# A change to a kernel

A Trainium2 kernel in Tile. Each change is traced through the code before it is run; then its result is given, and at the end why.

## The inputs

From the reference program:

~~~python
D_MODEL = 1024
BATCH = 1
SEQ = 512
DEPTH = 2
HEAD_DIM = 64
D_MIX = D_MODEL
DN_HEADS = 6
DN_WIDTH = DN_HEADS * HEAD_DIM
FX_HEADS = 6
FX_WIDTH = FX_HEADS * HEAD_DIM
POOL_GROUPS = 4
POOL_WIDTH = D_MIX - DN_WIDTH - FX_WIDTH
POOL_GROUP_DIM = POOL_WIDTH // POOL_GROUPS
POOL_WINDOWS = (2, 4, 8, 16)
CONV_WIDTH = 4
DN_CHUNK = 64
FX_BLOCK = 128
D_FF = 2816
N_EXPERTS = 8
TOP_K = 2
D_FF_EXPERT = 1536
N_DENSE = (DEPTH + 1) // 2
N_MOE = DEPTH // 2
EPS = 1e-6
N_IN = 4 * DN_WIDTH + 2 * DN_HEADS + 3 * FX_WIDTH + FX_HEADS + POOL_WIDTH
F32 = jnp.float32
DEPTH_2 = 1
CHUNK = 64
N_MEM = 256
A_HEADS = 8
A_HEAD_DIM = 64
A_WIDTH = A_HEADS * A_HEAD_DIM
DECAY_LORA = 64
AAA_LORA = 64
GATE_LORA = 128
LNX_EPS = 64e-5
B_BLOCKS = 8
B_WIDTH = 512
B_BLOCK_DIM = B_WIDTH // B_BLOCKS
B_CONV = 4
LRU_C = 8.0
X_HEADS = 4
X_HEAD_DIM = D_MODEL // X_HEADS
FFN_CONV = 3
NORM_EPS = 1e-6
RWKV_COLS = 3 * A_WIDTH + DECAY_LORA + AAA_LORA + GATE_LORA
_drawn_inputs = setup_inputs
def setup_inputs(seed=0):
    out = dict(first_inputs(seed))
    for name, value in second_inputs(seed + 1).items():
        if name != "x":
            out[name + "_2"] = value
    return out
def setup_inputs(seed=0):
    import zlib
    import numpy as np
    out = dict(_drawn_inputs(seed))
    spreads = {}
    factors = {'fx_qnorm': 3.849,
     'fx_knorm': 3.444,
     'b_in_2': 2.725,
     'k_k_2': 8.0,
     'k_a_2': 3.254,
     'lnx_g_2': 4.09,
     'lnx_b_2': 8.0,
     'conv_b_b_2': 3.892,
     'b_rg_a_2': 8.0,
     'b_rg_x_2': 8.0,
     'norm_x_g_2': 8.0,
     'norm_mem_g_2': 7.849,
     'ffn_conv_b_2': 33.618,
     'norm_ffn_g_2': 8.0}
    for name, (base, spread) in spreads.items():
        noise = np.random.default_rng([zlib.crc32(name.encode()), seed]).standard_normal(out[name].shape)
        drawn = base * np.exp(spread * noise) if base else spread * noise
        out[name] = __import__('jax').numpy.asarray(drawn.astype(out[name].dtype))
    for name, factor in factors.items():
        out[name] = (out[name] * factor).astype(out[name].dtype)
    return out
~~~

## The kernel

This version passes the check below. Parts that the changes do not touch are left out, as marked.

~~~python
import numpy as np
from contextlib import ExitStack
import concourse.bass as bass
import concourse.tile as tile
import concourse.bacc as bacc
from concourse import mybir
from concourse.bass_utils import run_bass_kernel_spmd
F32 = mybir.dt.float32
F32R = mybir.dt.float32r
I32 = mybir.dt.int32
U32 = mybir.dt.uint32
AF = mybir.ActivationFunctionType
ALU = mybir.AluOpType
AX = mybir.AxisListType.X
PSUM = bass.MemoryType.PSUM
DRAM = bass.MemoryType.DRAM
D, T, NM = 1024, 512, 256
DFF, DFE, NE = 2816, 1536, 8
CAP, CB = 160, 128
NEG = -1.0e30
EPS = 1e-6
EG = ((0, 8), (8, 12))
FG = ((0, 8), (8, 16), (16, 22))
def _blk(w, m=128):
    k, n = w.shape
    return np.ascontiguousarray(w.reshape(k // 128, 128, n // m, m).transpose(2, 1, 0, 3))
def _col(v):
    return np.ascontiguousarray(np.asarray(v).reshape(-1, 128).T)
def _consts():
    p = np.arange(128)
    c = {}
    c["ident"] = np.eye(128)
    same = (p[:, None] // 64) == (p[None, :] // 64)
    c["tri64"] = same & (p[:, None] <= p[None, :])
# ... lines 35 to 63 left out
CO, CA = _consts()
class Pack:
    def __init__(self):
        self.off, self.cols, self.n = {}, [], 0
    def add(self, name, a):
        a = np.asarray(a)
        assert a.shape[0] == 128 and a.ndim == 2, (name, a.shape)
        self.off[name] = (self.n, a.shape[1])
        self.n += a.shape[1]
        self.cols.append(a)
    def done(self):
        return np.ascontiguousarray(np.concatenate(self.cols, 1))
def prep_mixer(i, l, out, pk):
    w = np.asarray(i["w_in"])[l]
    qkvz, a, b, fx, f, pl = (w[:, :1536], w[:, 1536:1542], w[:, 1542:1548], w[:, 1548:2700],
                             w[:, 2700:2706], w[:, 2706:])
    out[f"wq{l}"] = _blk(np.concatenate([qkvz, pl], 1))
    fv = np.concatenate([fx[:, 768:], a, b, f], 1)
    fk4 = lambda m: np.ascontiguousarray(m.reshape(2, 4, 128, m.shape[1]).transpose(0, 2, 1, 3))
    fk = lambda m: np.ascontiguousarray(m.reshape(4, 2, 128, m.shape[1]).transpose(0, 2, 1, 3))
    out[f"wfv{l}"] = fk(fv)
    out[f"wfx{l}"] = np.stack([fk4(np.concatenate([fx[:, 128 * j:128 * j + 128],
                                                   fx[:, 384 + 128 * j:512 + 128 * j]], 1)) for j in range(3)])
    wo = np.asarray(i["w_out"])[l]
    out[f"wo_a{l}"] = _blk(wo[384:])
    out[f"wo_b{l}"] = _blk(wo[:384])
    P = f"L{l}."
    pk.add(P + "n1", _col(np.asarray(i["norm1"])[l]))
# ... lines 92 to 95 left out
    pk.add(P + "on", np.tile(np.asarray(i["dn_onorm"])[l], 2)[:, None])
# ... lines 97 to 104 left out
def prep_ffn0(i, out):
    out["f_gu"] = np.ascontiguousarray(np.stack([_blk(np.asarray(i["ffn_gate"])[0]),
                                                 _blk(np.asarray(i["ffn_up"])[0])], 1))
    dn = np.asarray(i["ffn_down"])[0]
    for g, (a, b) in enumerate(FG):
        out[f"f_dn{g}"] = _blk(dn[a * 128:b * 128])
def prep_moe(i, out):
    g, u, d = (np.asarray(i["moe_" + n])[0] for n in ("gate", "up", "down"))
    out["e_gu"] = np.ascontiguousarray(np.stack([np.stack([_blk(g[e]), _blk(u[e])], 1) for e in range(NE)]))
    for k, (a, b) in enumerate(EG):
        out[f"e_dn{k}"] = np.ascontiguousarray(np.stack([_blk(d[e][a * 128:b * 128]) for e in range(NE)]))
    gu = np.stack([g.reshape(NE, 8, 128, 2, 768), u.reshape(NE, 8, 128, 2, 768)], 4)
    out["s_gu"] = np.ascontiguousarray(gu.transpose(0, 3, 1, 2, 4, 5)).reshape(NE, 2, 8, 128, 1536)
    out["s_dn"] = np.ascontiguousarray(d.reshape(NE, 12, 128, D))
    out["router"] = np.ascontiguousarray(np.asarray(i["router"])[0].reshape(8, 128, NE).transpose(1, 0, 2))
def prep_b2(i, out, pk):
    g = lambda n: np.asarray(i[n + "_2"])[0]
    P = "B."
# ... lines 123 to 152 left out
def now(g):
    try:
        while True:
            next(g)
    except StopIteration as e:
        return e.value
# ... lines 159 to 161 left out
    def __init__(self, banks):
        self.t, self.n, self.q = 0.0, 0, []
        self.banks = {k: [0.0] * v for k, v in banks.items()}
        self.ev = {}
    def event(self, *k):
        return self.ev.setdefault(k, Event())
    def set(self, lat, *k):
        self.event(*k).t = self.t + lat
    def rel(self, tag, lat=1.0):
        self.banks.setdefault(tag, []).append(self.t + lat)
    def add(self, gen, rank=0):
        self.n += 1
        self.q.append([rank, self.n, gen, 0.0])
    def _ready(self, f):
        w = f[3]
        if isinstance(w, Event):
            return w.t
        if isinstance(w, str):
            b = self.banks[w]
            return min(b) if b else None
        return w
# ... lines 183 to 200 left out
    def __init__(self, nc):
        self.nc, self.F = nc, None
    def _cost(self, r):
        n = int(np.prod(r.shape[1:]))
        if self.F:
            self.F.t += max(n * (4 if r.dtype == F32 else 1) / 2400.0, 0.054)
    def matmul(self, o, l, r, **k):
        self._cost(r)
        return self.nc.tensor.matmul(o, l, r, **k)
    def transpose(self, o, a, i):
        self._cost(i)
        return self.nc.tensor.transpose(o, a, i)
class Net:
    def __init__(self, tc, es, A, po):
        self.tc, self.nc, self.A, self.po = tc, tc.nc, A, po
        self.pe = Tensor(tc.nc)
        self.F = Fibers({})
        pool = lambda n, b, **k: es.enter_context(tc.tile_pool(name=n, bufs=b, **k))
        self.C = pool("c", 1)
        self.W = pool("w", 2)
        self.P = pool("p", 2, space=PSUM)
        self.D = pool("d", 1, space=DRAM)
        nc = self.nc
        self.cst = self.C.tile([128, CA.shape[1]], F32, name="cst")
        nc.scalar.dma_start(self.cst, A["consts"])
        self.epst = {}
    def load_x(self, src):
        self.X = []
        for c in range(8):
            x = self.t("X", "h")
            self.nc.sync.dma_start(x, src[:, c])
            self.X.append(x)
    def spill_x(self):
        d = self.D.tile([128, 8, T], F32, name="xd", tag="xd", bufs=2)
        for c in range(8):
            self.nc.gpsimd.dma_start(d[:, c], self.X[c])
        return d
    def after(self, later, earlier):
        self.tc.add_manual_dep(later.ins, earlier.ins.name,
                               mybir.DependencyInfo(mybir.DependencyClass.NoSync, mybir.DependencyReason.DATA),
                               reason="order")
    def const(self, n):
        o, w = CO[n]
        return self.cst[:, o:o + w]
    def p(self, n, c=None):
        o, w = self.po[n]
        return self.par[:, o:o + w] if c is None else self.par[:, o + c:o + c + 1]
    def bias(self, v):
        if v not in self.epst:
            t = self.C.tile([128, 1], F32, name=f"eps{len(self.epst)}")
            self.nc.vector.memset(t, v)
            self.epst[v] = t
        return self.epst[v]
    def scope(self, bufs):
        self.BUFS = bufs
        es = ExitStack()
        self.M = es.enter_context(self.tc.tile_pool(name="m", bufs=1))
        a = self.A["params2" if "SV" in bufs else "params1"]
        self.par = self.M.tile([128, a.shape[1]], F32, name="par")
        self.nc.scalar.dma_start(self.par, a)
        return es
    B1 = {"x": 16, "h": 16, "z": 8, "t": 5, "u": 3, "g": 4, "q": 6, "B": 2}
    BM = {"h": 8, "t": 3, "u": 3, "rw": 4, "wh": 2, "wl": 2, "xa": 2, "xb": 2, "xh": 2, "xl": 2, "xs": 2,
          "hid": 2, "sg": 2, "hs": 2, "th": 2, "tl": 2, "tsec": 2, "y": 2, "ys": 1}
    B2 = {"x": 16, "h": 12, "t": 5, "u": 3, "q": 6, "MQ": 4, "G": 4, "SV": 1}
    def t(self, name, tag="t", shape=(128, T), dt=F32, bufs=None):
        return self.M.tile(list(shape), dt, name=name, tag=tag, bufs=bufs or self.BUFS.get(tag, 1))
    def sm(self, name, n):
        return self.M.tile([128, n], F32, name=name, tag="s_" + name, bufs=1)
    def ps(self, name="pm", shape=(128, T)):
        return self.P.tile(list(shape), F32, name=name, tag=name, bufs={"pm": 2, "pf": 3, "px": 3}[name])
    def split(self, src, name, tag="x", scale=None):
        nc = self.nc
        hi = self.t(name + "h", tag, dt=F32R)
        lo = self.t(name + "l", {"h": "z"}.get(tag, tag), dt=F32R)
        if scale is None:
            nc.scalar.activation(hi, src, AF.Copy)
            nc.vector.tensor_tensor(lo, src, hi.bitcast(F32), op=ALU.subtract)
        else:
            nc.scalar.activation(hi, src, AF.Copy, scale=scale)
            nc.vector.scalar_tensor_tensor(lo, src, scale, hi.bitcast(F32), op0=ALU.mult, op1=ALU.subtract)
        return hi, lo
    def split2(self, src, hi, lo):
        self.nc.scalar.activation(hi, src, AF.Copy)
        self.nc.vector.tensor_tensor(lo, src, hi.bitcast(F32), op=ALU.subtract)
        return hi, lo
    def hid_tiles(self, n):
        if "SV" not in self.BUFS:
            return [(self.t("hidh", "h", dt=F32R), self.t("hidl", "z", dt=F32R)) for _ in range(n)]
        lo = self.t("hidl", "SV", (128, 8, T), F32R)
        hi = [self.t("hidh", "G", (128, 4, T), F32R) for _ in range(2)]
        return [(hi[k // 4][:, k % 4], lo[:, k]) for k in range(n)]
    def wload(self, src, dims, eng=None):
        nc = self.nc
        n = int(np.prod(dims))
        raw = self.W.tile([128, 1024], F32, name="raw")[:, :n]
        hi = self.W.tile([128, 1024], F32R, name="whi")[:, :n]
        nc.sync.dma_start(raw, src)
        nc.scalar.activation(hi, raw, AF.Copy)
        lo = self.W.tile([128, 1024], F32R, name="wlo")[:, :n]
# ... lines 301 to 306 left out
    def acc(self, ps, ops, first=True, last=True, skip=False):
        n = len(ops)
        for j, (l, r) in enumerate(ops):
            self.pe.matmul(ps, l, r, start=first and j == 0, stop=last and j == n - 1,
                                  skip_group_check=skip)
    def mm3(self, ps, trip, first=True, last=True):
        ops = []
        for (wh, wl, ah, al) in trip:
            ops += [(wh, ah), (wh, al), (wl, ah)]
        self.acc(ps, ops, first, last)
    def lin(self, ps, w, acts, first=True, last=True):
        self.mm3(ps, [(w[0][:, k], w[1][:, k], a[0], a[1]) for k, a in enumerate(acts)], first, last)
    def norm_split(self, g):
        nc = self.nc
        acc = self.t("nacc")
        acts = []
        for c in range(8):
            acts.append(self.split(self.X[c], "xs", "x", g[:, c:c + 1]))
            if c == 0:
                nc.scalar.activation(acc, self.X[c], AF.Square)
            else:
                sq = self.t("nsq")
                nc.scalar.activation(sq, self.X[c], AF.Square)
                nc.vector.tensor_tensor(acc, acc, sq, op=ALU.add)
        return acts, acc
    def rstd(self, acc, n=D, eps=EPS, tag="pm"):
        return now(self.rstd_(acc, n, eps, tag))
    def rstd_(self, acc, n=D, eps=EPS, tag="px", done=lambda r: None):
        nc = self.nc
        w = acc.shape[-1] // 128
        yield tag
        ps = self.ps(tag)
        for i in range(w):
            self.pe.matmul(ps[:, i:i + 1], acc[:, 128 * i:128 * i + 128], self.const("ones")[:, 0:1],
                           start=True, stop=True)
        r = self.C.tile([128, 4], F32, name="rtm", tag="rtm", bufs=2)[:, :w]
        nc.scalar.activation(r, ps[:, :w], AF.Sqrt, scale=1.0 / n, bias=self.bias(eps))
        nc.vector.reciprocal(r, r)
        self.F.rel(tag, 0.8)
        done(r)
        dg = self.t("rdg")[:, :128 * w]
        for i in range(w):
            nc.vector.tensor_scalar(dg[:, 128 * i:128 * i + 128], self.const("ident"), r[:, i:i + 1], None,
                                    op0=ALU.mult)
        yield 3.0
        yield tag
        pb = self.ps(tag)[:, :128 * w]
        self.pe.matmul(pb, self.const("ones"), dg, start=True, stop=True)
        R = self.t("Rbc", "R", bufs=1)[:, :128 * w]
        nc.scalar.activation(R, pb, AF.Copy)
        self.F.rel(tag, 1.0)
        return R, r
    def tinv(self, nj, B):
        nc, c32 = self.nc, self.const
        NU = 8 * nj
# ... lines 362 to 376 left out
        for i in range(1, 16):
            pr = self.t("ipr")[:, :2 * i * i].rearrange("p (t k j) -> p t k j", t=2, k=i)
            A_ = lv(Lt, i * 32, [[528, 2], [0, i], [1, i]])
            T_ = lv(Tl, 0, [[528, 2], [1, i], [32, i]])
# ... lines 381 to 388 left out
        F = self.F
        yield 16.0
        for j in range(nj):
            yield "px"
            psY = self.ps("px", (128, 8, 32))
# ... lines 394 to 398 left out
            Y = self.t("Y5", shape=(128, 8, 32), tag="t")
# ... lines 400 to 404 left out
            psT = self.ps("px", (128, 2, 8, 32))
# ... lines 406 to 416 left out
        for j in range(nj):
            yield "px"
            psY = self.ps("px", (128, 8, 32))
# ... lines 420 to 423 left out
            Y = self.t("Y6", shape=(128, 8, 32), tag="t")
# ... lines 425 to 430 left out
            psU = self.ps("px", (128, 8, 32))
# ... lines 432 to 443 left out
    def tok_T(self, src, shift=0):
        nc = self.nc
        ps = self.ps("px", (128, 8, 64))
        idt = self.const("ident")
        for c in range(8):
            for q in (0, 64):
                o = (q + shift) % 128
                self.pe.matmul(ps[o:o + 64, c], src[q:q + 64, 64 * c:64 * c + 64], idt[q:q + 64, q:q + 64],
                                 start=True, stop=True)
        return ps
# ... lines 454 to 458 left out
        nc.scalar.activation(e, ab, AF.Exp, scale=-1.0)
        nc.vector.tensor_scalar(u, e, 1.0, None, op0=ALU.add)
        nc.scalar.activation(l, u, AF.Ln)
        nc.vector.tensor_scalar(d, u, -1.0, None, op0=ALU.add)
        nc.vector.tensor_tensor(d, e, d, op=ALU.subtract)
        nc.vector.reciprocal(u, u)
        nc.vector.tensor_tensor(d, d, u, op=ALU.mult)
        nc.vector.tensor_tensor(l, l, d, op=ALU.add)
        nc.vector.scalar_tensor_tensor(l, z, 0.0, l, op0=ALU.max, op1=ALU.add)
        return l
    def tm_group(self, src, kb, w, acts, outs, shared=False, eng=None):
        nb = 8 // kb
        for b in range(nb):
            hi, lo = self.wload(src[b], (kb, w), eng)
            for n in range(len(outs)):
                ns = slice(128 * n, 128 * n + 128)
                ops = []
                for kk in range(kb):
                    ah, al = acts[kb * b + kk]
                    ops += [(ah[:, ns], hi[:, kk]), (ah[:, ns], lo[:, kk]), (al[:, ns], hi[:, kk])]
                self.acc(outs[n], ops, b == 0 and not (shared and n % 2), b == nb - 1, shared)
    def stream(self, specs):
        specs, ahead = iter(specs), []
        def load():
            for a in specs:
                ahead.append(self.wload(*a))
                break
        def get():
            w = ahead.pop(0)
            load()
            return w
        load()
        return get
    def glin(self, ps, w, acts, first=True, last=True):
        n = len(acts)
        for k, a in enumerate(acts):
            self.mm3(ps, [(w[0][:, k], w[1][:, k], a[0], a[1])], first and k == 0, last and k == n - 1)
            yield 0
    def mixer(self, l):
        nc, A, L = self.nc, self.A, f"L{l}."
        F = self.F = self.pe.F = Fibers({"pm": 2, "pf": 3, "px": 3})
        on, done, rel = F.event, F.set, F.rel
        acts, acc = self.norm_split(self.p(L + "n1"))
        xd = self.spill_x()
        ident, bones, tri64 = self.const("ident"), self.const("bones"), self.const("tri64")
        g = {}
        cx = lambda a: a.rearrange("p (c x) -> p c x", c=8)
        tt, ts, stt, act = (nc.vector.tensor_tensor, nc.vector.tensor_scalar, nc.vector.scalar_tensor_tensor,
                            nc.scalar.activation)
        s24 = lambda n: self.sm(n, 24).rearrange("p (j c) -> p j c", j=3)
        bc = lambda a: a[:, :, None].to_broadcast([128, 8, 64])
        bx = lambda a: a[:, None, :].to_broadcast([128, 8, 64])
        flat = lambda a: a.rearrange("p k m -> p (k m)")
        fv = self.t("fv", "fv", (128, 4, 384), bufs=1)
        gt = self.sm("gt", 72).rearrange("p (n g) -> p n g", n=4)
        rk, br, ekd, lst, hb, nbe, qe, ssk, oss = (s24(n) for n in ("rk", "br", "ekd", "lst", "hb", "nbe", "qe", "ssk",
                                                                   "oss"))
        ssqt = self.sm("ssqt", 24).rearrange("p (j n h) -> p j n h", j=3, n=4)
        nck = self.sm("nck", 24).rearrange("p (n h) -> p n h", n=4)
        fg = self.sm("fg", 2)
        ts(fg[:, 0:1], self.p(L + "fq"), 0.125, None, op0=ALU.mult)
        nc.vector.memset(fg[64:128, 0:1], 1.0)
        nc.vector.tensor_copy(fg[:, 1:2], self.p(L + "fk"))
        hon = self.sm("hon", 1)
        ts(hon, self.p(L + "on"), 0.5, None, op0=ALU.mult)
        idr, car = self.causal_r()
        tri_x = self.state_tri()
        kF, KQ, kT, qd, MQ = ([None] * 3 for _ in range(5))
        BV = self.t("BV", "B", (128, 3, 8, 64))
        oT = self.t("oT", "B", (128, 3, 8, 64))
        xt, fo, zs, py, dn = [None] * 3, [None] * 3, [], [], []
        def silu2(y, out, tag="t"):
            th = self.t("th", tag)
            act(th, y, AF.Tanh, scale=0.5)
            if len(out.shape) == 3:
                th, y = cx(th), cx(y)
            stt(out, th, 1.0, y, op0=ALU.add, op1=ALU.mult)
        def conv(m, ps, out):
            raw, y = self.t("raw"), self.t("cy")
            tt(raw, ps, g["R"], op=ALU.mult)
            act(y, raw, AF.Copy, scale=self.p(L + "cv3", m))
            for s in range(1, 4):
                stt(y[:, s:], raw[:, :T - s], self.p(L + f"cv{3 - s}", m), y[:, s:], op0=ALU.mult, op1=ALU.add)
            silu2(y, out)
        def rstd():
            yield on("acc")
            def got(r):
                g["rT"] = r
                done(1.5, "rT")
            g["R"], _ = yield from self.rstd_(acc, done=got)
            done(1.0, "R")
        def dense():
            wq, wfv, wfx = A[f"wq{l}"], A[f"wfv{l}"], A[f"wfx{l}"]
            pool = nc.gpsimd
            specs = [(flat(wfv[b]), (2, 402)) for b in range(4)]
            order = [3, 4, 5, 0, 1, 2, 6, 7, 8]
            specs += [(flat(wq[m]), (8, 128), pool) for m in order]
            specs += [(flat(wfx[j, b]), (4, 256), pool) for j in range(3) for b in range(2)]
            specs += [(flat(wq[m]), (8, 128), pool) for m in (12, 13, 9, 10, 11)]
            specs += [(flat(A[f"wo_a{l}"][m]), (5, 128)) for m in range(8)]
            specs += [(flat(A[f"wo_b{l}"][m]), (3, 128)) for m in range(8)]
            get = self.stream(specs)
            pv = []
            for tag in ("pf", "pf", "pf", "px"):
                yield tag
                pv.append(self.ps(tag)[:, :402])
            yield from self.tm(2, get, acts, pv, at=lambda b, n: (b, n) == (3, 0) and done(1.5, "acc"))
            g["pv"] = pv
            done(0.2, "pv")
            for m in order:
                yield "pm"
                ps = self.ps("pm")
                yield from self.glin(ps, get(), acts)
                yield on("R")
                if m < 3:
                    KQ[m] = self.t("KQ", "q", (128, 8, 2, 64))
                    conv(m, ps, KQ[m][:, :, 1, :])
                else:
                    k = self.t("kF" if m < 6 else "vF", "h")
                    conv(m, ps, k)
                    if m < 6:
                        kF[m - 3] = k
                    else:
# ... lines 582 to 584 left out
            for j in range(3):
                tag = ("pm", "pf", "pm")[j]
                pq = []
                for _ in range(2):
                    yield tag
                    pq.append(self.ps(tag, (128, 2, 2, 2, 64)))
                yield from self.tm(4, get, acts, [pq[n // 2][:, n % 2].rearrange("p s h d -> p (s h d)")
                                                  for n in range(4)], True)
                xt[j] = x = self.t("fxt", "fxt", (128, 4, 2, 2, 65), bufs=3)
                ms = self.t("fms", "fms", (128, 4, 2, 2), bufs=3)
                for n in range(4):
# ... lines 596 to 601 left out
                    nc.vector.tensor_reduce(ms[:, n], sq, axis=AX, op=ALU.add)
                act(ms, ms, AF.Sqrt, scale=1.0 / 64, bias=self.bias(EPS))
                nc.vector.reciprocal(ms, ms)
                for n in range(4):
# ... lines 606 to 610 left out
            for j in range(2):
                yield "pm"
                ps = self.ps("pm")
                yield from self.glin(ps, get(), acts)
                x = self.t("pxx", "u")
                tt(x, ps, g["R"], op=ALU.mult)
# ... lines 617 to 620 left out
            for j in range(3):
                yield "pm"
                ps = self.ps("pm")
                yield from self.glin(ps, get(), acts)
                raw = self.t("zraw", "u")
                tt(raw, ps, g["R"], op=ALU.mult)
# ... lines 627 to 647 left out
            for a in (cat, dn):
                if a is dn:
                    yield on("dn")
                for m in range(8):
                    yield "pm"
                    ps = self.ps("pm")
                    yield from self.glin(ps, get(), a)
                    tt(self.X[m], self.X[m], ps, op=ALU.add)
                    rel("pm", 0.9)
        def to_h(psg, qi, lm, src):
            for cc in range(2):
                for hh in range(2):
                    r, o = slice(64 * cc, 64 * cc + 64), slice(64 * hh, 64 * hh + 64)
                    self.pe.matmul(psg[o, qi, :, cc::2], lm[:, r], src(hh), start=True, stop=True)
        def gates():
            yield on("rT")
            yield on("pv")
            for n in range(4):
                ts(gt[:, n], g["pv"][n][:, 384:402], g["rT"][:, n:n + 1], None, op0=ALU.mult)
                act(fv[:, n], g["pv"][n][:, :384], AF.Copy, scale=g["rT"][:, n:n + 1])
                rel(("pf", "pf", "pf", "px")[n], 0.8 + 0.5 * n)
# ... lines 669 to 671 left out
            tt(z[:, :, 6:12], gt[:, :, 12:18], gb[:, None, 6:12].to_broadcast([128, 4, 6]), op=ALU.add)
            ts(z[:, :, 6:12], z[:, :, 6:12], -1.0, None, op0=ALU.mult)
            sp = self.softplus(z.rearrange("p n g -> p (n g)"), 48, "gs").rearrange("p (n g) -> p n g", n=4)
            ea = self.sm("ea", 6)
# ... lines 676 to 678 left out
            act(gq[:, 1], gt[:, :, 6:12], AF.Tanh, scale=0.5)
            ts(gq[:, 1], gq[:, 1], 0.5, 0.5, op0=ALU.mult, op1=ALU.add)
            pre = self.sm("fpre", 24).rearrange("p (n h) -> p n h", n=4)
            nc.vector.memset(pre[:, 0], 0.0)
# ... lines 683 to 686 left out
            psg = self.ps("px", (128, 4, 3, 8))
            for qi, (lm, s) in enumerate(((ident, 0), (tri64, 0), (bones, 0), (ident, 1))):
                to_h(psg, qi, lm, lambda hh: gq[:, s, :, hh::2].rearrange("p n j -> p j n"))
            gh = self.sm("gh", 96).rearrange("p (q j c) -> p q j c", q=4, j=3)
            nc.vector.tensor_copy(gh, psg)
# ... lines 692 to 699 left out
            psc = self.ps("px", (128, 4, 6))
# ... lines 701 to 704 left out
        def keys():
# ... lines 706 to 716 left out
            b_h = g["b"]
            act(rk, ssk, AF.Sqrt, bias=self.bias(4 * EPS))
            nc.vector.reciprocal(rk, rk)
            tt(br, b_h, rk, op=ALU.mult)
# ... lines 721 to 731 left out
                psG = self.ps("px", (128, 8, 64))
# ... lines 733 to 743 left out
        def intra():
            for j in range(3):
# ... lines 746 to 751 left out
                psB = self.ps("px", (128, 8, 64))
# ... lines 753 to 759 left out
                ssq = self.ps("px", (128, 4, 2))
                for n in range(4):
                    self.pe.matmul(ssq[:, n], sq[:, 128 * n:128 * n + 128], self.const("hsel"), start=True, stop=True)
                nc.vector.tensor_copy(ssqt[:, j], ssq)
                rel("px", 0.5)
                yield on("dd", j)
                qd[j] = e = self.t("qd", "h")
                nc.gpsimd.tensor_tensor(cx(e), KQ[j][:, :, 1, :], cx(g["eG", j]), op=ALU.mult)
                MQ[j] = mq = self.t("MQ", "q", (128, 8, 2, 64))
                for half in range(2):
                    yield "px"
                    psM = self.ps("px", (128, 4, 2, 64))
                    for c4 in range(4):
                        c = 4 * half + c4
                        for q in (0, 64):
                            self.pe.matmul(psM[q:q + 64, c4], kF[j][q:q + 64, 64 * c:64 * c + 64],
                                           KQ[j][q:q + 64, c], start=True, stop=True)
                    s4 = slice(4 * half, 4 * half + 4)
                    tt(mq[:, s4], psM, cx(g["dd", j])[:, s4, None, :].to_broadcast([128, 4, 2, 64]), op=ALU.mult)
                    rel("px", 1.0)
            Bm = lambda j, r, c, s: MQ[j][r, c, 0, s]
            Bm.halves = (slice(0, 128),)
            yield 1.0
            g["U"] = yield from self.tinv(3, Bm)
            done(0.8, "U")
        def values():
            for j in range(3):
                yield on("rk")
                yield on("c", 6 + j)
                yield "px"
                psV = self.tok_T(g["v", j])
                tt(BV[:, j], psV, bc(hb[:, j]), op=ALU.mult)
                rel("px", 0.9)
            psq_t = yield "px"
            psq = self.ps("px", (128, 1, 3, 8))
            to_h(psq, 0, ident, lambda hh: ssqt[:, :, :, hh])
            ts(qe, psq[:, 0], 64.0 * EPS, 256.0 * EPS * EPS, op0=ALU.mult, op1=ALU.add)
            rel("px", 0.5)
            done(0.5, "BV")
        def scan():
            yield on("U")
            yield on("BV")
            U, S = g["U"], None
            sc = lambda n, t, b: self.t(n, t, (128, 3, 64), bufs=b)
            w = lambda a, c: a[:, :, c:c + 1].to_broadcast([128, 3, 64])
            for c in range(8):
                cs = slice(64 * c, 64 * c + 64)
                if c == 0:
                    Xc = BV[:, :, 0]
                else:
                    yield "px"
                    psX = self.ps("px", (128, 3, 64))
                    for j in range(3):
                        for q in (0, 64):
                            self.pe.matmul(psX[q:q + 64, j], kF[j][q:q + 64, cs], S[q:q + 64, j],
                                           start=True, stop=True)
                    Xc = sc("Xc", "sc", 1)
                    tt(Xc, psX, w(nbe, c), op=ALU.mult)
                    tt(Xc, Xc, BV[:, :, c], op=ALU.add)
# ... lines 819 to 821 left out
                psV = self.ps("px", (128, 3, 64))
# ... lines 823 to 834 left out
                    psS = self.ps("px", (128, 3, 64))
# ... lines 836 to 848 left out
                psO = self.ps("px", (128, 3, 64))
# ... lines 850 to 857 left out
                S = Sn
            done(0.0, "scan")
            for j in range(3):
                sq = self.t("hsq")
                act(cx(sq), oT[:, j], AF.Square)
                nc.vector.tensor_reduce(oss[:, j], cx(sq), axis=AX, op=ALU.add)
            stt(oss, oss, 1.0 / 64, qe, op0=ALU.mult, op1=ALU.add)
            act(oss, oss, AF.Sqrt)
            nc.vector.reciprocal(oss, oss)
            yield 4.0
            yield on("z")
            for j in range(3):
# ... lines 870 to 872 left out
                ps = self.ps("px", (128, 8, 64))
                for c in range(8):
                    for q in (0, 64):
                        r = slice(q, q + 64)
                        self.pe.matmul(ps[r, c], oT[r, j, c], ident[r, r], start=True, stop=True)
                o = self.t("on")
                stt(cx(o), ps, hon, cx(zs[j]), op0=ALU.mult, op1=ALU.mult)
# ... lines 880 to 883 left out
        def heads():
            yield on("U")
            for h in range(6):
                j, hh = h // 2, h % 2
                yield on("xt", j)
                if h > 1:
                    yield on("S", h - 2, 3)
                fs[h] = []
                for s in range(2):
                    yield "pf"
                    ps = self.ps("pf")
                    for n in range(4):
                        self.pe.transpose(ps[0:65, 128 * n:128 * n + 128], xt[j][:, n, s, hh], ident)
                    f = self.t("fF", "g")
                    act(f[0:65], ps[0:65], AF.Copy, scale=fg[0:65, s:s + 1])
# ... lines 899 to 901 left out
        def attend(k):
            for u in range(k, 24, 3):
                h, i = u // 4, u % 4
                j, hh = h // 2, h % 2
                yield on("fs", h)
                if u:
                    yield on("S", (u - 1) // 4, (u - 1) % 4)
                if (hh, i) == (0, 0):
                    fo[j] = self.t("fo", "z")
                q, kk = fs[h]
                N = 128 * (i + 1)
# ... lines 913 to 919 left out
                P = self.t("fP", "q", (128, 2, T))[:, 0]
                act(P[:, :N], ps[:, :N], AF.Exp, bias=nm[:, 0:1], accum_out=nm[:, 1:2])
                nc.vector.reciprocal(nm[:, 2:3], nm[:, 1:2])
                ts(P[:, :N], P[:, :N], nm[:, 2:3], None, op0=ALU.mult)
                yield 1.6 + 0.4 * (i + 1)
                for jj in range(i + 1):
                    self.pe.transpose(ps[:, 128 * jj:128 * jj + 128], P[:, 128 * jj:128 * jj + 128], ident)
                act(P[:, :N], ps[:, :N], AF.Copy)
                yield 0.4 + 0.12 * (i + 1)
                r = slice(64 * hh, 64 * hh + 64)
                for jj in range(i + 1):
                    self.pe.matmul(ps[r, 0:128], fv[:, jj, 64 * h:64 * h + 64],
                                   P[:, 128 * jj:128 * jj + 128], start=jj == 0, stop=jj == i)
                act(fo[j][r, 128 * i:N], ps[r, 0:128], AF.Copy)
                rel("pf", 0.5)
                if (hh, i) == (1, 3):
                    done(0.5, "fo", j)
        for rank, gen in enumerate((rstd(), gates(), scan(), intra(), keys(), decay(), values())):
# ... lines 938 to 944 left out
        self.pe.F = None
    def tm(self, kb, get, acts, outs, shared=False, at=lambda b, n: None):
        nb = 8 // kb
        for b in range(nb):
            hi, lo = get()
            for n in range(len(outs)):
                ns = slice(128 * n, 128 * n + 128)
# ... lines 952 to 958 left out
    def state_tri(self):
        if not hasattr(self, "_trix"):
            nc = self.nc
            t = self.M.tile([128, 2, 64], F32, name="trix", bufs=1)
            for k, n in enumerate(("tri64", "ident")):
                m = self.const(n)
                nc.vector.tensor_tensor(t[:, k], m[:, 0:64], m[:, 64:128], op=ALU.add)
            self._trix = (t[:, 0], t[:, 1])
        return self._trix
# ... lines 968 to 986 left out
    def causal_r(self):
        if not hasattr(self, "_cr"):
            t = self.M.tile([128, 2, 128], F32R, name="car", bufs=1)
            self.nc.vector.tensor_copy(t[:, 0], self.const("ident"))
            self.nc.vector.tensor_copy(t[:, 1], self.const("causal"))
            self._cr = (t[:, 0], t[:, 1])
        return self._cr
    def swiglu(self, f, pg, pu, R):
        nc = self.nc
        tg, tu, sg = self.t("tg"), self.t("tu"), self.t("sg")
        nc.vector.tensor_tensor(tg, pg, R, op=ALU.mult)
        nc.scalar.activation(sg, tg, AF.Silu)
        nc.vector.tensor_tensor(tu, pu, R, op=ALU.mult)
        nc.vector.tensor_tensor(tu, tu, sg, op=ALU.mult)
        return tu
    def ffn(self, gu, dns, g, groups, act=None):
        nc = self.nc
        acts, acc = self.norm_split(g)
        R = None
        for gi, (a, b) in enumerate(groups):
            hid = []
            hs = self.hid_tiles(b - a)
            for f in range(a, b):
                pp = []
                for s in range(2):
# ... lines 1012 to 1015 left out
                    if R is None:
                        R, _ = self.rstd(acc)
# ... lines 1018 to 1024 left out
    def mix2(self):
        nc, A = self.nc, self.A
        ident, bones = self.const("ident"), self.const("bones")
        acts, acc = self.norm_split(self.p("B.n1"))
        xd = self.spill_x()
# ... lines 1030 to 1032 left out
        hv = (slice(0, 64), slice(64, 128))
        stt, ts, tt, act = (nc.vector.scalar_tensor_tensor, nc.vector.tensor_scalar, nc.vector.tensor_tensor,
                            nc.scalar.activation)
        M_, A_, S_ = ALU.mult, ALU.add, ALU.subtract
        def proj(m):
            w = self.wload(wi[m].rearrange("p k m -> p (k m)"), (8, 128))
            ps = self.ps("pm")
            self.lin(ps, w, acts)
            if "R" not in st:
                st["R"] = self.rstd(acc)[0]
            return ps
        def scaled(m):
            ps = proj(m)
            o = self.t("pr", "u")
            tt(o, ps, st["R"], op=M_)
            return o
        small, used = self.M.tile([128, 112], F32, name="b2small", bufs=1), [0]
        def pc(n, w):
            used[0] += w
            return small[:, used[0] - w:used[0]]
        omu, mub = pc("omu", 14), pc("mub", 14)
        ts(omu, self.p("B.mu"), -1.0, 1.0, op0=M_, op1=A_)
        tt(mub, self.p("B.mu"), self.p("B.bi")[:, 0:14], op=M_)
        hw0, ha0, hka, oka, hga, hgx = (pc(n, 4) for n in ("hw0", "ha0", "hka", "oka", "hga", "hgx"))
        for o, n in ((hw0, "w0"), (ha0, "a0"), (hka, "ka"), (hga, "ga"), (hgx, "gx")):
            ts(o, self.p("B." + n), 0.5, None, op0=M_)
        ts(oka, hka, -1.0, 1.0, op0=M_, op1=A_)
        hbi = pc("hbi", 16)
        ts(hbi, self.p("B.bi")[:, 22:38], 0.5, None, op0=M_)
        def shifted(m, o):
            pr = scaled(m)
            act(o, pr, AF.Identity, scale=omu[:, m:m + 1], bias=self.p("B.bi", m))
            stt(o[:, 1:], pr[:, :-1], self.p("B.mu", m), o[:, 1:], op0=M_, op1=A_)
            tt(o[:, 0:1], o[:, 0:1], mub[:, m:m + 1], op=S_)
            return o
        rg = self.t("rg", "lw", (128, 2, 4, 64))
        nc.scalar.dma_start(rg, A["b_rg"])
        c1, mc1, cb2 = pc("c1", 4), pc("mc1", 4), pc("cb2", 4)
        ts(c1, self.p("B.lam"), -1.0, None, op0=M_)
        spl = self.softplus(c1, 4, "lr")
        ts(c1, spl, 4.0, None, op0=M_)
        ts(mc1, spl, -4.0, None, op0=M_)
        tt(cb2, self.p("B.cw3"), self.p("B.bi")[:, 14:18], op=M_)
        tt(cb2, cb2, self.p("B.cb"), op=A_)
# ... lines 1077 to 1084 left out
            psg = [self.ps("px"), self.ps("px")]
# ... lines 1086 to 1110 left out
        md = self.D.tile([128, 8, T], F32, name="md")
# ... lines 1112 to 1134 left out
        act(pg, pg, AF.Tanh, scale=0.5)
        ts(pg, pg, 0.5, 0.5, op0=M_, op1=A_)
        rr = self.t("rr", "R2")
        act(rr, ssq, AF.Sqrt)
        ts(rr, rr, 1e-12, None, op0=ALU.max)
        nc.vector.reciprocal(rr, rr)
        G, MQ, bkT = [], [], []
        SV = self.t("SV", "SV", (128, 8, 2, 4, 64))
        LC = pc("LC", 32).rearrange("p (j c) -> p j c", j=4)
# ... lines 1144 to 1146 left out
        vd = self.D.tile([128, 4, T], F32, name="vd")
        m2 = self.const("m2").rearrange("p (y i) -> p y i", y=2)[:, None].to_broadcast([128, 4, 2, 64])
        q2 = lambda n: self.t(n, "q", (128, 2, T))
        for j in range(4):
            rv = q2("rv")
            r, v = shifted(j, rv[:, 0]), shifted(8 + j, rv[:, 1])
            psW, psA = self.ps("px"), self.ps("px")
# ... lines 1154 to 1158 left out
            act(ta, psA, AF.Tanh, scale=0.5, bias=ha0[:, j:j + 1])
            ts(s1, s1, 1.0, None, op0=A_)
            nc.vector.tensor_tensor_scan(sc, cm, s1, 0.0, M_, A_)
            EE = q2("EE")
# ... lines 1163 to 1166 left out
            psR = self.ps("px")
# ... lines 1168 to 1181 left out
            for h in range(2):
                p = hv[h]
                stt(g[p, :, h, 0, 1:], cx(kn)[p, :, 1:], -1.0, cx(Ep)[p, :, :63], op0=M_, op1=M_)
                ts(g[p, :, h, 0, 0], cx(kn)[p, :, 0], -1.0, None, op0=M_)
                tt(g[p, :, h, 1], cx(r)[p], cx(Ep)[p], op=M_)
            psV = self.tok_T(v, 64)
# ... lines 1188 to 1192 left out
            psb = self.ps("px")
# ... lines 1194 to 1201 left out
                    ps = self.ps("px", (128, 4, 2, 64))
# ... lines 1203 to 1214 left out
            for h in range(2):
                psT = self.ps("px", (128, 8, 64))
                for c in range(8):
                    for b in range(2):
                        o = hv[h] if b == 0 else hv[1 - h]
                        self.pe.matmul(psT[o, c], bk[hv[h], b, 64 * c:64 * c + 64], ident[hv[h], hv[h]],
                                         start=True, stop=True)
                bt = self.t("bkT", "h", (128, 8, 64))
# ... lines 1223 to 1228 left out
        U = now(self.tinv(4, Bm))
# ... lines 1230 to 1232 left out
            psX = self.ps("px", (128, 4, 64))
# ... lines 1234 to 1243 left out
            psS = self.ps("px", (128, 4, 64))
# ... lines 1245 to 1250 left out
                psZ = self.ps("px", (128, 4, 64))
# ... lines 1252 to 1271 left out
        td = self.D.tile([128, 8, T], F32, name="td")
# ... lines 1273 to 1287 left out
            psm = self.ps("px")
# ... lines 1289 to 1301 left out
            psR, psG = self.ps("px"), self.ps("px")
# ... lines 1303 to 1325 left out
    def route(self, g):
# ... lines 1327 to 1332 left out
        ps = self.ps("px")
# ... lines 1334 to 1337 left out
        pt = self.ps("px")[:, :32].rearrange("p (n e) -> p n e", n=4)
        for n in range(4):
            self.pe.transpose(pt[:, n], lf[0:8, 128 * n:128 * n + 128], self.const("ident")[0:8, 0:8])
        s4 = lambda n: self.sm(n, 32).rearrange("p (n e) -> p n e", n=4)
        lg, sel, gates = s4("rlg"), s4("rsel"), s4("rgate")
# ... lines 1343 to 1364 left out
    def moe_init(self):
        nc = self.nc
        self.xe = self.D.tile([NE * CAP + 1024, D], F32, name="xe")
        self.ye = self.D.tile([NE * CAP, D], F32, name="ye")
        self.flag = self.C.tile([1, 1], I32, name="flag")
        with self.tc.tile_pool(name="zero", bufs=1) as zp:
            z = zp.tile([128, D], F32, name="zero")
            nc.gpsimd.memset(z, 0.0)
            for r in range(NE * CAP // 128):
                nc.gpsimd.dma_start(self.xe[128 * r:128 * r + 128], z)
    def squares(self):
        nc = self.nc
        acc = self.t("nacc")
        for c in range(8):
            if c == 0:
                nc.scalar.activation(acc, self.X[c], AF.Square)
            else:
                sq = self.t("nsq")
                nc.scalar.activation(sq, self.X[c], AF.Square)
                nc.vector.tensor_tensor(acc, acc, sq, op=ALU.add)
        return acc
    def moe(self, g, xin):
        nc, A = self.nc, self.A
        ident = self.const("ident")
        tt, ts, act = nc.vector.tensor_tensor, nc.vector.tensor_scalar, nc.scalar.activation
        M_ = ALU.mult
        xe = self.xe
# ... lines 1392 to 1398 left out
        psc = self.ps("px")
# ... lines 1400 to 1402 left out
        pst = self.ps("px")[:, :8]
        self.pe.matmul(pst, self.const("ones"), tot, start=True, stop=True)
        fl = self.sm("mfl", 2)
        nc.vector.tensor_reduce(fl[:, 0:1], pst, axis=AX, op=ALU.max)
        ts(fl[:, 1:2], fl[:, 0:1], float(CAP), None, op0=ALU.is_gt)
        nc.vector.tensor_copy(self.flag, fl[0:1, 1:2])
        st = self.sm("mst", 96).rearrange("p (q n e) -> p q n e", q=3, n=4)
# ... lines 1410 to 1433 left out
        idx = self.M.tile([128, 2, 2, 4], I32, name="idx", bufs=1)
# ... lines 1435 to 1445 left out
                ps = self.ps("px")
# ... lines 1447 to 1455 left out
        def fetch(e):
            xa, xb = self.t("xa", "xa", (128, D)), self.t("xb", "xb", (128, D))
            nc.scalar.dma_start(xa, xe[e * CAP:e * CAP + 128])
            nc.scalar.dma_start(xb[0:32], xe[e * CAP + 128:e * CAP + 160])
            return xa, xb
# ... lines 1461 to 1465 left out
                ps = self.ps("px", (128, 4, 128))
# ... lines 1467 to 1470 left out
            ps = self.ps("px", (128, 8, 32))
# ... lines 1472 to 1475 left out
        def weights(src, n):
            raw = self.t("raw", "rw", (128, 1536))[:, :n]
            hi, lo = (self.t(k, k, (128, 1536), F32R)[:, :n] for k in ("wh", "wl"))
            nc.sync.dma_start(raw, src)
            act(hi, raw, AF.Copy)
            tt(lo, raw, hi.bitcast(F32), op=ALU.subtract)
            return raw, hi, lo
        def block(ps, sec, a, w, n, first, last):
            raw, hi, lo = w
            ah, al, as_ = a
            for b, p in enumerate(ps):
                s = slice(n * b, n * b + n)
                self.pe.matmul(p, ah, hi[:, s], start=first, stop=False)
                self.pe.matmul(p, ah, lo[:, s], start=False, stop=False)
                self.pe.matmul(p, al, hi[:, s], start=False, stop=last)
            q = n * len(ps) // 4
            for b in range(4):
                self.pe.matmul(sec[32 * b:32 * b + 32], as_, raw[:, q * b:q * b + q], start=first, stop=last,
                                 tile_position=(0, 32 * b), skip_group_check=True)
# ... lines 1495 to 1515 left out
                ps = self.ps("px", (128, 3, 128))
# ... lines 1517 to 1521 left out
            ps = self.ps("px", (128, 3, 64))
# ... lines 1523 to 1526 left out
        def hid_T():
            return (self.t("th", "th", (128, 12, 128), F32R), self.t("tl", "tl", (128, 12, 128), F32R),
                    self.t("tsec", "tsec", (128, 2, 2, 3, 32)))
# ... lines 1530 to 1532 left out
            py, sec = [self.ps("px") for _ in range(2)], self.ps("px")[:, :256]
# ... lines 1534 to 1547 left out
        for e in range(NE):
# ... lines 1549 to 1552 left out
            T_ = hid_T()
# ... lines 1554 to 1570 left out
                ps = self.ps("px")
# ... lines 1572 to 1577 left out
    def moe_dense(self, g):
        nc, A = self.nc, self.A
# ... lines 1580 to 1583 left out
        for e in range(NE):
            dg = self.t("rdg")
            for n in range(4):
                nc.vector.tensor_scalar(dg[:, 128 * n:128 * n + 128], self.const("ident"), gates[:, n, e:e + 1], None,
                                        op0=ALU.mult)
            pb = self.ps("px")
            self.pe.matmul(pb, self.const("ones"), dg, start=True, stop=True)
            GR = self.t("GR", "g")
# ... lines 1592 to 1613 left out
    def add_lin(self, wd, acts):
        nc = self.nc
        for m in range(8):
            w = self.wload(wd[m].rearrange("p k m -> p (k m)"), (8, 128))
            ps = self.ps("pm")
            self.lin(ps, w, acts)
            nc.vector.tensor_tensor(self.X[m], self.X[m], ps, op=ALU.add)
    def mem_kv(self):
        nc, A = self.nc, self.A
# ... lines 1623 to 1636 left out
        K = [self.t("cK", "MQ", (128, 4, NM)) for _ in range(2)]
        V = [self.t("cV", "MQ", (128, D)) for _ in range(2)]
# ... lines 1639 to 1649 left out
    def cross(self):
        nc, A = self.nc, self.A
        ident = self.const("ident")
        K, V = self.mem_kv()
# ... lines 1654 to 1656 left out
        for m in range(8):
# ... lines 1658 to 1660 left out
            if R is None:
                R, _ = self.rstd(acc)
# ... lines 1663 to 1666 left out
        for h in range(4):
            PT = self.t("PT", "q", (128, 2, T))
            for n in range(4):
                ns = slice(128 * n, 128 * n + 128)
                ps = self.ps("px")[:, :NM]
# ... lines 1672 to 1675 left out
                P = self.t("cP")[:, :NM]
# ... lines 1677 to 1692 left out
        nc, A = self.nc, self.A
        def act(f, pg, pu, R):
            pr, y = self.t("tg"), self.t("cy")
            nc.vector.tensor_tensor(pr, pg, R, op=ALU.mult)
            nc.scalar.activation(y, pr, AF.Identity, scale=self.p("B.fw2", f), bias=self.p("B.fb", f))
            for s in range(1, 3):
                nc.vector.scalar_tensor_tensor(y[:, s:], pr[:, :T - s], self.p(f"B.fw{2 - s}", f), y[:, s:],
                                               op0=ALU.mult, op1=ALU.add)
            nc.scalar.activation(y, y, AF.Gelu_apprx_tanh)
            tu = self.t("tu")
            nc.vector.tensor_tensor(tu, pu, R, op=ALU.mult)
            nc.vector.tensor_tensor(tu, tu, y, op=ALU.mult)
            return tu
        self.ffn(A["b_gu"], [A[f"b_dn{k}"] for k in range(3)], self.p("B.nf"), FG, act)
    def final(self, out):
        nc, g = self.nc, self.p("B.nfin")
        acc = self.squares()
        R, _ = self.rstd(acc)
        for c in range(8):
            o = self.t("out")
            nc.vector.scalar_tensor_tensor(o, self.X[c], g[:, c:c + 1], R, op0=ALU.mult, op1=ALU.mult)
            nc.sync.dma_start(out[:, c], o)
def prep(i):
    arr, pk, pk2 = {}, Pack(), Pack()
    for l in range(2):
        prep_mixer(i, l, arr, pk)
    prep_ffn0(i, arr)
    prep_moe(i, arr)
    prep_b2(i, arr, pk2)
    arr["consts"], arr["params1"], arr["params2"] = CA, pk.done(), pk2.done()
    return arr, {**pk.off, **pk2.off}
def program(N, parts, x, out):
    A, nc, tc = N.A, N.nc, N.tc
# ... lines 1726 to 1739 left out
    if "e1" in parts:
        xout = N.D.tile([128, 8, T], F32, name="xmoe")
# ... lines 1742 to 1764 left out
PARTS = ("m0", "f0", "m1", "e1", "r", "c", "g", "n")
def kernel(**inputs):
# ... lines 1767 to 1769 left out
    A = {n: nc.dram_tensor(f"in_{n}_dram", a.shape, mybir.dt.from_np(a.dtype), kind="ExternalInput").ap()
         for n, a in arr.items()}
    out = nc.dram_tensor("out_0_dram", [128, 8, T], F32, kind="ExternalOutput").ap()
# ... lines 1773 to 1779 left out
~~~

## The check

Each version is built for the chip and then run in the instruction-level simulator with its race detector on. The run must end, and the outputs must be finite and agree with the reference within bounds. A version can fail by a data race, a semaphore race, a deadlock, NaN or inf, wrong values, a read of memory that it has not written, or a refusal by the build. The simulator fills memory that was never written with NaN and refuses most reads of bytes that still belong to an earlier tile. Tile gives a tile its slot at its first write; tiles of one tag take their slots in the order in which the code first writes them, while other ready work may be reordered; a deadlock over slots is found when the kernel is built. The race detector takes semaphore waits and drains, with what follows from them, as order. Queue order serves between TensorE's matmuls and transposes, except in the row-tile case below; on another engine it does not order a compute instruction's write after an earlier compute instruction's read, whatever the distance. It also counts as data races, when nothing orders them, two engines on one PSUM bank and 32-partition quadrant, reads included; two matmuls from different row tiles of one tiling mode into one bank and quadrant; and two Pool instructions in which different Q7 cores both read or both write the same 16 partitions, the cores being counted from each operand's start partition. A wait on an engine's compute instruction covers its earlier compute instructions. Most reads of SBUF or PSUM bytes last written under another tensor's name are refused, padding included.

## Change 1, to the kernel above

~~~diff
--- before.py
+++ after.py
@@ -477,6 +477,8 @@
                     ah, al = acts[kb * b + kk]
                     ops += [(ah[:, ns], hi[:, kk]), (ah[:, ns], lo[:, kk]), (al[:, ns], hi[:, kk])]
                 self.acc(outs[n], ops, b == 0 and not (shared and n % 2), b == nb - 1, shared)
+    def flat(self, a):
+        return a.rearrange("p k m -> p (k m)")
     def stream(self, specs):
         specs, ahead = iter(specs), []
         def load():
@@ -498,6 +500,16 @@
         nc, A, L = self.nc, self.A, f"L{l}."
         F = self.F = self.pe.F = Fibers({"pm": 2, "pf": 3, "px": 3})
         on, done, rel = F.event, F.set, F.rel
+        wq, wfv, wfx = A[f"wq{l}"], A[f"wfv{l}"], A[f"wfx{l}"]
+        pool = nc.gpsimd
+        specs = [(self.flat(wfv[b]), (2, 402)) for b in range(4)]
+        order = [3, 4, 5, 6, 7, 8, 0, 1, 2]
+        specs += [(self.flat(wq[m]), (8, 128), pool) for m in order]
+        specs += [(self.flat(wfx[j, b]), (4, 256), pool) for j in range(3) for b in range(2)]
+        specs += [(self.flat(wq[m]), (8, 128), pool) for m in (12, 13, 9, 10, 11)]
+        specs += [(self.flat(A[f"wo_a{l}"][m]), (5, 128)) for m in range(8)]
+        specs += [(self.flat(A[f"wo_b{l}"][m]), (3, 128)) for m in range(8)]
+        get = self.stream(specs)
         acts, acc = self.norm_split(self.p(L + "n1"))
         xd = self.spill_x()
         ident, bones, tri64 = self.const("ident"), self.const("bones"), self.const("tri64")
@@ -508,7 +520,6 @@
         s24 = lambda n: self.sm(n, 24).rearrange("p (j c) -> p j c", j=3)
         bc = lambda a: a[:, :, None].to_broadcast([128, 8, 64])
         bx = lambda a: a[:, None, :].to_broadcast([128, 8, 64])
-        flat = lambda a: a.rearrange("p k m -> p (k m)")
         fv = self.t("fv", "fv", (128, 4, 384), bufs=1)
         gt = self.sm("gt", 72).rearrange("p (n g) -> p n g", n=4)
         rk, br, ekd, lst, hb, nbe, qe, ssk, oss = (s24(n) for n in ("rk", "br", "ekd", "lst", "hb", "nbe", "qe", "ssk",
@@ -548,16 +559,6 @@
             g["R"], _ = yield from self.rstd_(acc, done=got)
             done(1.0, "R")
         def dense():
-            wq, wfv, wfx = A[f"wq{l}"], A[f"wfv{l}"], A[f"wfx{l}"]
-            pool = nc.gpsimd
-            specs = [(flat(wfv[b]), (2, 402)) for b in range(4)]
-            order = [3, 4, 5, 0, 1, 2, 6, 7, 8]
-            specs += [(flat(wq[m]), (8, 128), pool) for m in order]
-            specs += [(flat(wfx[j, b]), (4, 256), pool) for j in range(3) for b in range(2)]
-            specs += [(flat(wq[m]), (8, 128), pool) for m in (12, 13, 9, 10, 11)]
-            specs += [(flat(A[f"wo_a{l}"][m]), (5, 128)) for m in range(8)]
-            specs += [(flat(A[f"wo_b{l}"][m]), (3, 128)) for m in range(8)]
-            get = self.stream(specs)
             pv = []
             for tag in ("pf", "pf", "pf", "px"):
                 yield tag
@@ -779,7 +780,11 @@
                     rel("px", 1.0)
             Bm = lambda j, r, c, s: MQ[j][r, c, 0, s]
             Bm.halves = (slice(0, 128),)
-            yield 1.0
+            yield "px"
+            psq = self.ps("px", (128, 1, 3, 8))
+            to_h(psq, 0, ident, lambda hh: ssqt[:, :, :, hh])
+            ts(qe, psq[:, 0], 64.0 * EPS, 256.0 * EPS * EPS, op0=ALU.mult, op1=ALU.add)
+            rel("px", 0.5)
             g["U"] = yield from self.tinv(3, Bm)
             done(0.8, "U")
         def values():
@@ -790,11 +795,6 @@
                 psV = self.tok_T(g["v", j])
                 tt(BV[:, j], psV, bc(hb[:, j]), op=ALU.mult)
                 rel("px", 0.9)
-            psq_t = yield "px"
-            psq = self.ps("px", (128, 1, 3, 8))
-            to_h(psq, 0, ident, lambda hh: ssqt[:, :, :, hh])
-            ts(qe, psq[:, 0], 64.0 * EPS, 256.0 * EPS * EPS, op0=ALU.mult, op1=ALU.add)
-            rel("px", 0.5)
             done(0.5, "BV")
         def scan():
             yield on("U")
~~~

### Trace

1. Hunks in order.
- (a) Adds method `flat(self, a)` on `Net`, a view only.
- (b) In `mixer`, builds `wq, wfv, wfx, pool, specs, order, get` before `norm_split`. `order` becomes `[3, 4, 5, 6, 7, 8, 0, 1, 2]`. The first `wload` (pool `w`, tags raw, whi, wlo, two slots each) is now issued ahead of the norm.
- (c) Drops the local lambda `flat`.
- (d) Drops the same block from `dense`.
- (e) In `intra`, `yield 1.0` becomes a px bank, `to_h` into `psq`, the `ts` into `qe`, and a `rel`.
- (f) Drops that block from `values`.

2. Hunks a, c and d: names. `dense` uses `get` and `order` as closure variables. Both are assigned in `mixer` before any generator is run, and the printed part of `dense` assigns neither of them. `A` and `l` exist where the block now stands: `nc, A, L = self.nc, self.A, f"L{l}."` precedes it. Every printed use of `flat` inside `mixer` was in the moved block and now reads `self.flat`. Parts of `mixer` are left out, so a use there cannot be excluded or claimed. `self.flag` is a different attribute, and no printed attribute is called `flat`.

3. Does the stream still hand out the right weights? `stream` calls `load()` once, and each `get` pops one tile and loads the next. The specs are 4 wfv, 9 wq in `order`, 6 wfx, 5 wq, 8 wo_a, 8 wo_b, 40 in all. The consumers:
- `tm(2, …)` makes 8//2 = 4 gets.
- `for m in order` makes 9; its first get yields m=3, its fourth m=6, its last m=2.
- Three `tm(4, …)` make 2 each, 6 in all.
- Then come two, three, and 2×8 gets.

The total is 4+9+6+2+3+16 = 40. Since the loop runs over the same `order` list as the specs, block m meets block m throughout. The shapes stay (2,402)=804, (8,128)=1024, (4,256)=1024, (5,128)=640 and (3,128)=384, each within 1024.

4. Can the early first load stick on a slot? Pool `w` has two slots per tag. At entry at most the earlier phase's weight tiles are in use, and their readers are matmuls written earlier in the code, none of which depend on this mixer. The load reads an ExternalInput, and its split needs only `raw`. The norm takes tiles of pool `m` (tags x and t), which are disjoint from pool `w`. No wait returns from the norm to that load, and the second load happens at the first `get`, as it did. The interior of `wload` is partly left out, but the call carries the same arguments. Nothing found.

5. Reordering: does the loop body depend on q coming second? For m=6: `m < 3` is false, so a tile `vF` with tag h is written by `conv`, and the else branch handles v (partly left out). For m=0: `KQ[0]` with tag q is written at `[:, :, 1, :]`. `conv` takes raw, cy and th of tag t (five slots) without yielding, and the coefficients go by m: `self.p(L + "cv3", m)`. Each trip's values therefore do not depend on its place in the order.

6. Tag h, 16 slots: can v tiles placed ahead of the `qd` tiles make a cycle? The first writes now run kF×3, vF×3, with `qd` after, as `qd[j]` is made in `intra`, which reads `KQ[j]`. If a `qd` must wait for a slot, a vF can free one: it is read by `self.tok_T(g["v", j])` in `values`. That reader waits on `rk` and `("c", 6 + j)`. `rk` comes from `ssk` in `keys`, whose printed lines need `b` and key norms. `values` then multiplies by `hb`, whose writer is left out. No printed line makes any of these need KQ or qd. So, on the printed lines, a vF can drain without any `qd`, and v before q takes nothing from that chain. The users of h in `decay` and `keys` are partly left out and cannot be counted. From the printed lines no ring forms.

7. Tag q, six slots: KQ×3 and MQ×3, among others. `MQ[j]` is made after `KQ[j]` is read, and `fP` comes from `attend`, which waits on `fs`. `heads` sets that up only after `U`, hence after all MQ. The relative order of these is unchanged by moving v forward.

8. Hunks e and f: who writes `ssqt` before `psq` reads it? In `intra`, each trip runs `nc.vector.tensor_copy(ssqt[:, j], ssq)`, with `ssq` filled for n = 0..3. After j = 0, 1, 2 all 3×4×2 = 24 columns on 128 partitions are written. The new block follows that loop in the same generator, so the write precedes the read in code order and Tile makes the semaphore. Had the old place stayed, `values` could have reached `psq` once v was done, before q; the move answers that hazard.

9. Is all of `psq` filled? `psq` is (128,1,3,8). `to_h` runs cc, hh over 0..1: the output is `psg[o, 0, :, cc::2]`, 64 partitions by 3×4 columns. The lhsT is `ident[:, r]`, 128×64, and the rhs `ssqt[:, :, :, hh]`, 128×3×4. The four calls cover both halves and both parities: 24 columns on 128 partitions. Each has `start=True`, and on the second parity the cleared bits do no harm, because clearing touches bits and not data, as the Trainium skill's PSUM page states, and nothing accumulates. The `ts` on VectorE reads one PSUM input and writes SBUF, which is legal.

10. Does the consumer of `qe` come after its new writer? `scan` begins with `yield on("U")`, and `done(0.8, "U")` follows `tinv`, which follows the `ts`. The read `stt(oss, oss, 1.0 / 64, qe, …)` is after that. In layer 1 the single slot of `s_qe` is rewritten after layer 0's scan read, which Tile orders by the slot release.

11. PSUM px accounting: `yield "px"` takes one of three entries and `rel("px", 0.5)` returns it. In `intra` the prior psM was released at the end of its trip, so no bank is held while this one is asked for. `tinv` asks for its own px later. In `values` the yield, tile and rel left together, and `done(0.5, "BV")` remains. `psq_t` is not read in any printed line. The bank's matmuls and the VectorE read depend on each other through the tile, so Tile orders them.

12. Removed `yield 1.0`: was it holding back a read of MQ? It is a number in the fibre model, not a semaphore. `Bm` reads MQ, all of which was written earlier in this generator, so Tile still orders it. It closes as timing only.

13. Weighing. No certain fault appears. The riskiest new access is the read of `ssqt` by `to_h` in its new place, closed by `nc.vector.tensor_copy(ssqt[:, j], ssq)` three times earlier in the same generator. The leftover risk is a slot cycle among tiles of tags h and t through left-out lines, or an unseen use of `flat`. The forecast is a pass, with deadlock the likeliest alternative.

Verdict before the run: it passes the check (chance of passing: 82 in 100).

### Result

The version passed the check.

## Why change 1 passed

A near version read memory that it had not written, or went out of bounds:

~~~text
RuntimeError: Attempt to read data for sbuf tensor ssqt_189 (id: 56) accessed memory that's uninitialized
~~~

From that version to this one:

~~~diff
--- before.py
+++ after.py
@@ -781,5 +781,9 @@
             Bm = lambda j, r, c, s: MQ[j][r, c, 0, s]
             Bm.halves = (slice(0, 128),)
-            yield 1.0
+            yield "px"
+            psq = self.ps("px", (128, 1, 3, 8))
+            to_h(psq, 0, ident, lambda hh: ssqt[:, :, :, hh])
+            ts(qe, psq[:, 0], 64.0 * EPS, 256.0 * EPS * EPS, op0=ALU.mult, op1=ALU.add)
+            rel("px", 0.5)
             g["U"] = yield from self.tinv(3, Bm)
             done(0.8, "U")
@@ -792,9 +796,4 @@
                 tt(BV[:, j], psV, bc(hb[:, j]), op=ALU.mult)
                 rel("px", 0.9)
-            psq_t = yield "px"
-            psq = self.ps("px", (128, 1, 3, 8))
-            to_h(psq, 0, ident, lambda hh: ssqt[:, :, :, hh])
-            ts(qe, psq[:, 0], 64.0 * EPS, 256.0 * EPS * EPS, op0=ALU.mult, op1=ALU.add)
-            rel("px", 0.5)
             done(0.5, "BV")
         def scan():
~~~

The place most easily broken is the read of `ssqt` by `to_h(psq, 0, ident, lambda hh: ssqt[:, :, :, hh])`. Its only printed writer is `nc.vector.tensor_copy(ssqt[:, j], ssq)` in `intra`, once per `j`; that the squares it copies come from that trip's queries is inferred, since the lines that make `sq` are left out. Tile takes dependencies from the order in which the code writes the instructions, so the generator that reaches its line first decides which comes first.

In the near version the block stands at the end of `values`, which waits on `on("rk")`, `on("c", 6 + j)` and px banks; no printed wait there names `ssqt`. With `order = [3, 4, 5, 6, 7, 8, 0, 1, 2]` the v blocks come before the q blocks, so `values` could finish before `intra` had filled `ssqt`. The message names `ssqt_189` as uninitialized, which fits.

In the passing version the block follows the `for j in range(3)` loop inside `intra`, so all three copies are written earlier in the same generator. `scan` still reads `qe` only after `yield on("U")`, and `done(0.8, "U")` comes after the `ts` into `qe`. In the kernel before the change, q blocks preceded v blocks in `order`, which likely protected the old place. The rule comes from the code and the message.

On a chip. No chip run of this version is shown, and a pass in the simulator leaves that open.

The trace in hindsight. The forecast was right. Step 8 decided it: it found the three copies into `ssqt` ahead of the read in one generator, and named the hazard of the old place, which the near run then showed. Step 10 closed the other end, `qe` before `scan`. The counts hold on recount: 40 weight loads against 4+9+6+2+3+16 gets, and 24 columns in `ssqt` and `psq`. Steps 2, 4, 5 and 6 rested partly on left-out lines. The result settles their doubts for the build and the simulator: no slot cycle in tag h, and no lost use of the lambda `flat`.

To carry over. When a change reorders the work that feeds cooperating generators, check for each shared tile that its reader follows every writer in code order, for instance in the same generator or behind an event set after the last write.
